# A change to a kernel

A Trainium2 kernel in Tile for eight cores. Each change is traced through the code before it is run; then its result is given, and at the end why.

## The inputs

From the reference program:

~~~python
D_MODEL = 2048
BATCH = 1
SEQ = 256
DEPTH = 1
N_META = 16
ATTN_HEADS = 8
ATTN_HEAD_DIM = 128
D_ATTN = ATTN_HEADS * ATTN_HEAD_DIM
D_SSM = D_MODEL // 2
SSM_GROUP = 16
SSM_GROUPS = D_SSM // SSM_GROUP
SSM_STATE = 64
D_FF = 5632
CONV_WIDTH = 3
Q_BLOCK = 128
EPS = 1e-6
IN_SPLITS = [D_ATTN, D_ATTN, D_ATTN, ATTN_HEADS, D_SSM, D_MODEL, D_MODEL]
N_IN = sum(IN_SPLITS)
IN_OFFSETS = [int(o) for o in np.cumsum(IN_SPLITS)[:-1]]
kernel_name = "hybrid_s5_forgetting_attn_convffn"
_drawn_inputs = setup_float32
def setup_float32(seed: int = 0) -> dict:
    key = jax.random.key(0)
    ks = jax.random.split(key, 24)
    nrm = lambda k, s, sc: jax.random.normal(k, s, jnp.float32) * sc
    Dp = DEPTH
    n_idx = jnp.arange(SSM_STATE, dtype=jnp.float32)
    return {
        "x": nrm(ks[0], (BATCH, SEQ, D_MODEL), 1.0),
        "meta": nrm(ks[1], (N_META, D_MODEL), 1.0),
        "g_mix": 1.0 + nrm(ks[2], (Dp, D_MODEL), 0.01),
        "w_in": nrm(ks[3], (Dp, D_MODEL, N_IN), D_MODEL ** -0.5),
        "b_f": jax.random.uniform(ks[4], (Dp, ATTN_HEADS), jnp.float32, 1.0, 6.0),
        "lam_re": -0.5 + nrm(ks[5], (Dp, SSM_GROUPS, SSM_STATE), 0.01),
        "lam_im": math.pi * n_idx + nrm(ks[6], (Dp, SSM_GROUPS, SSM_STATE), 0.01),
        "log_dt": jax.random.uniform(ks[7], (Dp, SSM_GROUPS), jnp.float32, math.log(1e-3), math.log(1e-1)),
        "b_re": nrm(ks[8], (Dp, SSM_GROUPS, SSM_STATE, SSM_GROUP), (2 * SSM_GROUP) ** -0.5),
        "b_im": nrm(ks[9], (Dp, SSM_GROUPS, SSM_STATE, SSM_GROUP), (2 * SSM_GROUP) ** -0.5),
        "c_re": nrm(ks[10], (Dp, SSM_GROUPS, SSM_GROUP, SSM_STATE), (2 * SSM_STATE) ** -0.5),
        "c_im": nrm(ks[11], (Dp, SSM_GROUPS, SSM_GROUP, SSM_STATE), (2 * SSM_STATE) ** -0.5),
        "d_skip": nrm(ks[12], (Dp, D_SSM), 1.0),
        "w_glu": nrm(ks[13], (Dp, D_SSM, 2 * D_MODEL), D_SSM ** -0.5),
        "w_attn_o": nrm(ks[14], (Dp, D_ATTN, D_MODEL), D_ATTN ** -0.5),
        "w_out": nrm(ks[15], (Dp, D_MODEL, D_MODEL), D_MODEL ** -0.5),
        "g_ffn": 1.0 + nrm(ks[16], (Dp, D_MODEL), 0.01),
        "w_up": nrm(ks[17], (Dp, D_MODEL, 2 * D_FF), D_MODEL ** -0.5),
        "conv_w": nrm(ks[18], (Dp, CONV_WIDTH, D_FF), CONV_WIDTH ** -0.5),
        "conv_b": nrm(ks[19], (Dp, D_FF), 0.01),
        "w_down": nrm(ks[20], (Dp, D_FF, D_MODEL), D_FF ** -0.5),
        "g_final": 1.0 + nrm(ks[21], (D_MODEL,), 0.01),
    }
def setup_float32(seed=0):
    import zlib
    import numpy as np
    out = dict(_drawn_inputs(seed))
    spreads = {}
    factors = {'g_mix': 8.0,
     'lam_re': 64.0,
     'lam_im': 38.68,
     'log_dt': 38.832,
     'b_re': 54.008,
     'b_im': 53.864,
     'c_re': 54.44,
     'c_im': 54.864,
     'g_ffn': 32.797,
     'conv_b': 45.794,
     'g_final': 30.56}
    for name, (base, spread) in spreads.items():
        noise = np.random.default_rng([zlib.crc32(name.encode()), seed]).standard_normal(out[name].shape)
        drawn = base * np.exp(spread * noise) if base else spread * noise
        out[name] = __import__('jax').numpy.asarray(drawn.astype(out[name].dtype))
    for name, factor in factors.items():
        out[name] = (out[name] * factor).astype(out[name].dtype)
    return out
def setup_inputs():
    return {k: jnp.asarray(v).astype(jnp.bfloat16) for k, v in setup_float32(0).items()}
~~~

## The kernel

This version passes the check below. Parts that the changes do not touch are left out, as marked.

~~~python
import math
from concourse import mybir
import concourse.bass as bass
BF = mybir.dt.bfloat16
F32 = mybir.dt.float32
AF = mybir.ActivationFunctionType
OP = mybir.AluOpType
AX = mybir.AxisListType
GR = [list(range(8))]
ALL = ("core_a", "core_b", "hbm")
L = 272
T0 = 14
NT = 258
NU = 256
D = 2048
EPS = 1e-6
MAGIC = 12582912.0
TWO_PI = 2.0 * math.pi
# ... lines 19 to 40 left out
def kernel(tc, ins, outs):
    nc = tc.nc
    V, S, G, T, SY = nc.vector, nc.scalar, nc.gpsimd, nc.tensor, nc.sync
# ... lines 44 to 47 left out
    w_up = ins["w_up"][0]
# ... lines 49 to 51 left out
    with (
        tc.manual_schedule(),
        tc.sbuf_pool(name="wts", bufs=1) as wp,
        tc.sbuf_pool(name="cst", bufs=1) as cp,
        tc.sbuf_pool(name="act", bufs=1) as ap,
        tc.sbuf_pool(name="tmp", bufs=2) as tp,
        tc.psum_pool(name="pacc", bufs=7) as pa,
        tc.psum_pool(name="pss", bufs=1) as pss,
    ):
        def psum(name, dt=F32, shape=None):
            return pa.tile(shape or [128, 512], dt, name=name, tag="pa")
        table = S.preload_act_table_set
        act = S.activation
        Yr = ap.tile([128, 8, NT], BF, name="Yr")
        Or = ap.tile([128, 8, NT], BF, name="Or")
        Mr = [ap.tile([128, 8, 260], BF, name=f"Mr{j}") for j in range(2)]
        Hr = [ap.tile([128, 8, 260], BF, name=f"Hr{j}") for j in range(2)]
        SSr = [ap.tile([8, 130], F32, name=f"SSr{j}") for j in range(2)]
        xT = ap.tile([128, 16, L], BF, name="xT")
        Ar = [Yr[:, :, 0:NU], Or[:, :, 0:NU], Mr[0][:, :, 0:NU], Mr[1][:, :, 0:NU]]
        Ar += [xT[:, 0:8, 0:NU], xT[0:64, 8:16, 0:NU]]
        recvs = [Yr, Or, *Mr, *Hr, *SSr, xT]
        with tc.collective(replica_groups=GR, shared_outs=[r[:] for r in recvs], sems=16) as cc:
            sems = iter(cc.sems)
            def bcast(dst, src, pat="R p f -> S p R f"):
                sem = next(sems)
                inc = cc.remote_dma_broadcast_einops(dst, src, remote_sem=sem, repeat=pat)
                cc.wait_inc(sem, inc, acquire=[dst])
            X = [ap.tile([128, D], BF, name=f"X{b}") for b in range(2)]
            SY.dma_start(out=X[0][:], in_=x[0:128, :])
            SY.dma_start(out=X[1][:], in_=x[128:256, :])
            ldt = cp.tile([8, 1], BF, name="ldt")
            S.dma_start(out=ldt[:], in_=ins["log_dt"][0].rearrange("(g o) -> g o", o=1))
            lam = cp.tile([8, 2, 64], BF, name="lam")
            S.dma_start(out=lam[:, 0, :], in_=ins["lam_re"][0])
            S.dma_start(out=lam[:, 1, :], in_=ins["lam_im"][0])
            rows = cp.tile([16, 128], BF, name="rows")
            S.dma_start(out=rows[:], in_=ins["g_mix"][0].rearrange("(k p) -> k p", p=128))
            Xm = Mr[0][0:16].rearrange("p r f -> p (r f)")[:, 0:D]
            S.dma_start(out=Xm, in_=ins["meta"][:, :])
            xm8 = cp.tile([128, 256], BF, name="xm8")
            S.dma_start(out=xm8[:], in_=ins["meta"][:, :].rearrange("t (c f) -> (t c) f", f=256))
            table("natural_log_exp_and_others")
            pid = SY.partition_id()
            def wslice(w, off, n):
                return w[:, bass.ds(pid * n + off, n)].rearrange("(k p) n -> p k n", p=128)
            Wuk = wp.tile([128, 16, 256], BF, name="Wuk", tag="t1")
            Wu, Wk = Wuk[:, :, 0:128], Wuk[:, :, 128:256]
            SY.dma_start(out=Wu, in_=wslice(w_in, 3080, 128))
            SY.dma_start(out=Wk, in_=wslice(w_in, 1024, 128))
            Wqv = wp.tile([128, 16, 257], BF, name="Wqv", tag="t2")
            Wq, Wv = Wqv[:, :, 0:128], Wqv[:, :, 128:257]
            SY.dma_start(out=Wq, in_=wslice(w_in, 0, 128))
            SY.dma_start(out=Wv[:, :, 0:128], in_=wslice(w_in, 2048, 128))
            SY.dma_start(out=Wv[:, :, 128:129], in_=wslice(w_in, 3072, 1))
            bfc = cp.tile([128, 1], BF, name="bfc")
            bff = cp.tile([128, 1], F32, name="bff")
            SY.dma_start(out=bfc[:], in_=ins["b_f"][0:1, 0:1].to_broadcast([128, 1]))
            Wa = wp.tile([128, 16, 256], BF, name="Wa", tag="wa")
            SY.dma_start(out=Wa[:], in_=wslice(w_in, 4104, 256))
            Wb = wp.tile([128, 16, 256], BF, name="Wb", tag="wb")
            SY.dma_start(out=Wb[:], in_=wslice(w_in, 6152, 256))
            Wo = wp.tile([128, 8, 256], BF, name="Wo")
            SY.dma_start(out=Wo[:], in_=ins["w_attn_o"][0].rearrange("(k p) n -> p k n", p=128))
            onesf = cp.tile([128, 128], F32, name="onesf")
            V.memset(onesf[:], 1.0)
            onesL = cp.tile([128, L], BF, name="onesL")
# ... lines 119 to 121 left out
            G.affine_select(out=idf[:], in_=onesf[:], compare_op=OP.is_equal, fill=0.0, base=0, pattern=[[-1, 128]], channel_multiplier=1)
# ... lines 123 to 125 left out
            G.dma_start(out=brow[:, 0], in_=ins["b_re"][0].rearrange("g p c -> p g c"))
            G.dma_start(out=brow[:, 1], in_=ins["b_im"][0].rearrange("g p c -> p g c"))
            crow = cp.tile([128, 2, 64], BF, name="crow")
            G.dma_start(out=crow[:, 0], in_=ins["c_re"][0].rearrange("g c p -> (g c) p"))
            G.dma_start(out=crow[:, 1], in_=ins["c_im"][0].rearrange("g c p -> (g c) p"))
            ti = cp.tile([128, L], F32, name="ti")
            G.iota(ti[:], pattern=[[1, L]], base=0, channel_multiplier=0, allow_small_or_imprecise_dtypes=True)
            gmask = cp.tile([128, 8], BF, name="gmask")
            gm1 = cp.tile([128, 8], BF, name="gm1")
            G.affine_select(out=gm1[:], in_=onesL[:, 0:8], compare_op=OP.is_ge, fill=0.0, base=0, pattern=[[-16, 8]], channel_multiplier=1)
            G.affine_select(out=gmask[:], in_=gm1[:], compare_op=OP.is_ge, fill=0.0, base=15, pattern=[[16, 8]], channel_multiplier=-1)
            msel = cp.tile([128, 16], F32, name="msel")
            ms1 = cp.tile([128, 16], F32, name="ms1")
            G.affine_select(out=ms1[:], in_=onesf[:, 0:16], compare_op=OP.is_ge, fill=0.0, base=0, pattern=[[-8, 16]], channel_multiplier=1)
            G.affine_select(out=msel[:], in_=ms1[:], compare_op=OP.is_ge, fill=0.0, base=7, pattern=[[8, 16]], channel_multiplier=-1)
            epsc = cp.tile([128, 1], F32, name="epsc")
            V.memset(epsc[:], EPS)
            hpi = cp.tile([128, 1], F32, name="hpi")
            V.memset(hpi[:], math.pi / 2)
# ... lines 145 to 148 left out
            ss = cp.tile([128, 3], F32, name="ss")
            V.memset(ss[:], 1.0)
            fz = cp.tile([128, 3], F32, name="fz")
            V.memset(fz[:], 0.0)
            Utri = cp.tile([128, L], BF, name="Utri")
            G.affine_select(out=Utri[:], in_=onesL[:], compare_op=OP.is_ge, fill=0.0, base=0, pattern=[[1, L]], channel_multiplier=-1)
            cmask = cp.tile([128, 128], BF, name="cmask")
            G.affine_select(out=cmask[:], in_=zer[:], compare_op=OP.is_ge, fill=NEG, base=0, pattern=[[-1, 128]], channel_multiplier=1)
            W1 = ap.tile([128, 8 * 144], BF, name="W1", tag="W1")
            W2 = ap.tile([128, 8 * 144], BF, name="W2", tag="W2")
            G.memset(W1[:], 0.0)
            G.memset(W2[:], 0.0)
            gm = cp.tile([128, 16], F32, name="gm")
            pt = psum("pt", BF, [128, 16])
            T.transpose(pt[:], rows[:], idb[0:16, 0:16])
            V.tensor_copy(gm[:], pt[:])
            SY.dma_start(out=rows2[2:3, :], in_=ins["d_skip"][:, :])
            SY.dma_start(out=rows2[0:2, :], in_=ins["g_ffn"][0].rearrange("(k p) -> k p", p=128))
            cwf = ins["conv_w"][0].rearrange("j (a p) -> (j a) p", p=64)
            cbf = ins["conv_b"][0].rearrange("(a p) -> a p", p=64)
            SY.dma_start(out=rows2[3:36, 0:64], in_=cwf)
            SY.dma_start(out=rows2[3:35, 64:128], in_=cwf[1:33])
            SY.dma_start(out=rows2[36:47, 0:64], in_=cbf)
# ... lines 172 to 177 stand in the diff
            sc = cp.tile([8, 12, 64], F32, name="sc")
            lr, li = lam[:, 0, :], lam[:, 1, :]
            V.tensor_scalar(sc[:, 0], lr, dt[:], None, op0=OP.mult)
            V.tensor_scalar(sc[:, 1], li, dt[:], 1.0 / TWO_PI, op0=OP.mult, op1=OP.mult)
            V.tensor_scalar(sc[:, 2], sc[:, 1], MAGIC, MAGIC, op0=OP.add, op1=OP.subtract)
            th = prow[:, 0, 0]
            V.tensor_tensor(th, sc[:, 1], sc[:, 2], op=OP.subtract)
            mag = prow[:, 1, 0]
            act(mag, sc[:, 0], AF.Exp)
            V.tensor_copy(prow[:, 0, 1], th)
# ... lines 188 to 211 stand in the diff
            def x_tr(kk):
                px = psum("px", BF, [128, 2, L])
                for k in range(2):
                    for b, (o, n) in enumerate(TB):
                        T.transpose(px[:, k, o:o + n], XB[b][:, 128 * (2 * kk + k):128 * (2 * kk + k) + 128], idb[0:n, 0:n])
                PX.append(px)
            def x_hi(k):
                S.activation(xT[:, k, :], PX[k // 2][:, k % 2], AF.Copy, scale=gm[:, k:k + 1])
            def x_lo(k):
                V.scalar_tensor_tensor(xL[:, k, :], PX[k // 2][:, k % 2], gm[:, k:k + 1], xT[:, k, :], op0=OP.mult, op1=OP.subtract)
            rsl = cp.tile([128, 3], F32, name="rsl")
            rsc = cp.tile([128, 3], F32, name="rsc")
            R = cp.tile([128, L], F32, name="R")
            S12 = [ap.tile([128, 1032], BF, name=f"S{j}", tag=f"s{j}") for j in range(2)]
# ... lines 226 to 231 stand in the diff
                    PT = cp.tile([128, 4, 8], F32, name="PT")
                    pP = psum("pP", F32, [128, 4, 8])
                    for j in range(2):
                        T.transpose(pP[:, j, :], prow[:, j].rearrange("g a p -> g (a p)"), idf[0:8, 0:8])
# ... lines 236 to 241 stand in the diff
                        T.transpose(pB[:, j], brow[:, j].rearrange("p g c -> p (g c)"), idb[0:64, 0:64])
                    BT = cp.tile([128, 2, 2, 64], BF, name="BT")
                    V.tensor_copy(BT[:, 0], pB[:])
                    V.tensor_copy(BT[:, 1, 0], pB[:, 1])
                    V.tensor_scalar(BT[:, 1, 1], pB[:, 0], -1.0, None, op0=OP.mult)
                    expand(0)
                if kk == 3:
# ... lines 249 to 271 stand in the diff
                    dg = tp.tile([128, 128], F32, name="dg", tag="dg", bufs=3)
                    V.tensor_scalar(dg[0:n, 0:n], idf[0:n, 0:n], rsc[0:n, b:b + 1], None, op0=OP.mult)
                    T.matmul(pR[:, o:o + n], lhsT=onesf[0:n, :], rhs=dg[0:n, 0:n], start=True, stop=True)
                V.tensor_copy(R[:], pR[:, 0:L])
            stream = []
            def fill(n):
                while n > 0 and stream:
                    n -= stream.pop(0)()
            def proj(w, c0, n, t0, nt, done, fine=False):
                box = []
                def step(src, k, start, stop):
                    def go():
                        if start:
                            box.append(psum("ps"))
                        T.matmul(box[0][0:n, 0:nt], lhsT=w[:, k, c0:c0 + n], rhs=src[:, k, t0:t0 + nt], start=start, stop=stop)
                        if stop:
                            done(box[0])
                        return 1
                    return go
                a = [step(xT, k, k == 0, k == 15 and not fine) for k in range(16)]
                b = [step(xL, k, False, k == 15) for k in range(16)] if fine else []
                return a, b
            uT = ap.tile([128, L], BF, name="uT")
            PU = []
            stream += proj(Wu, 0, 128, 0, L, PU.append)[0]
            kT = ap.tile([128, 2, L], BF, name="kT")
            qT = ap.tile([128, 2, NT], BF, name="qT")
            def k_done(ps):
                kf = tp.tile([128, L], F32, name="kf", tag="tf", bufs=6)
# ... lines 301 to 325 stand in the diff
                def step(k):
                    def go():
                        if k == 0 and b == 0:
                            V.tensor_copy(bff[:], bfc[:])
                        if k == 0:
                            box.append(psum("pv"))
                        pv = box[0]
                        T.matmul(pv[0:n, 0:129], lhsT=xT[:, k, o:o + n], rhs=Wv[:, k, :], start=(k == 0), stop=(k == 15))
                        if k == 15:
                            S.activation(Vt[0:n, b], pv[0:n, 0:128], AF.Copy, scale=rsc[0:n, b:b + 1])
                            V.tensor_scalar(fz[0:n, b:b + 1], pv[0:n, 128:129], rsc[0:n, b:b + 1], bff[0:n], op0=OP.mult, op1=OP.add)
                        return 0.5
                    return go
# ... lines 339 to 352 stand in the diff
                p1 = psum("p1")
                p2 = psum("p2")
                T.matmul(p2[:, 0:L], lhsT=S12[1][:, g], rhs=uT[:], start=True, stop=True)
                T.matmul(p1[:, 0:L], lhsT=S12[0][:, g], rhs=uT[:], start=True, stop=True)
                p2s = tp.tile([128, L], BF, name="p2s", tag="tb", bufs=8)
                S.activation(p2s[:], p2[:, 0:L], AF.Copy)
                ra = tp.tile([128, L], F32, name="ra", tag="tf", bufs=6)
                rb = tp.tile([128, L], F32, name="rb", tag="tf", bufs=6)
                V.tensor_tensor(ra[:], p1[:, 0:L], COS[:, g], op=OP.mult)
                G.tensor_tensor(rb[:], p2s[:], SIN[:, g], op=OP.mult)
# ... lines 363 to 372 stand in the diff
                return gc
# ... lines 374 to 416 stand in the diff
                pP2 = psum("pP2", F32, [128, 2, 8])
                for j in range(2):
                    T.transpose(pP2[:, j, :], prow[:, 2 + j].rearrange("g a p -> g (a p)"), idf[0:8, 0:8])
                V.tensor_copy(PT[:, 2:4], pP2[:])
                pC = psum("pC", BF, [128, 2, 128])
# ... lines 422 to 435 stand in the diff
                V.scalar_tensor_tensor(lf[:, 0], fz[:], -1.0, fz[:], op0=OP.mult, op1=OP.min)
                act(lf[:, 1], lf[:, 0], AF.Exp)
                act(lf[:, 1], lf[:, 1], AF.Ln, bias=onesf[:, 0:1])
                V.tensor_scalar(lf[:, 2], fz[:], -1.0, 0.0, op0=OP.mult, op1=OP.max)
                V.tensor_tensor(lf[:, 3], lf[:, 1], lf[:, 2], op=OP.add)
                V.tensor_copy(hl[:, 0], lf[:, 3])
                V.tensor_tensor(hl[:, 1], lf[:, 3], hl[:, 0], op=OP.subtract)
            blocks = [(14, 2, 16), (16, 128, 144), (144, 128, 272)]
            order = (2, 1, 0)
            oT = ap.tile([128, NT], BF, name="oT")
            PSC, MX, PP = {}, {}, {}
            def scores():
                for qi in order:
                    q0, nq, nk = blocks[qi]
                    qs = q0 - T0
                    psc = PSC[qi] = psum("psc")
                    for a_, b_ in ((0, 0), (1, 0), (0, 1)):
                        T.matmul(psc[0:nq, 0:nk], lhsT=qT[:, a_, qs:qs + nq], rhs=kT[:, b_, 0:nk], start=(a_ + b_ == 0), stop=False)
                    T.matmul(psc[0:nq, nk - nq:nk], lhsT=idb[0:nq, 0:nq], rhs=cmask[0:nq, 0:nq], start=False, stop=False)
            def softmax_in():
                for qi in order:
# ... lines 457 to 459 left out
                    for b, o, n in kb:
                        for j in range(2):
                            T.matmul(psc[0:nq, o:nk], lhsT=hl[0:n, j, b:b + 1].to_broadcast([n, nq]), rhs=Utri[0:n, 0:nk - o], start=False, stop=(b == kb[-1][0] and j == 1))
                for qi in order:
                    q0, nq, nk = blocks[qi]
                    psc = PSC[qi]
                    mx = MX[qi] = tp.tile([128, 4], F32, name="mx", tag="mx", bufs=3)
                    V.reduce_max(mx[0:nq, 0:1], psc[0:nq, 0:nk], axis=AX.X)
                    V.tensor_scalar(mx[0:nq, 1:2], mx[0:nq, 0:1], -1.0, None, op0=OP.mult)
                    P = PP[qi] = tp.tile([128, L], BF, name="P", tag="tb", bufs=8)
                    act(P[0:nq, 0:nk], psc[0:nq, 0:nk], AF.Exp, bias=mx[0:nq, 1:2], accum_out=mx[0:nq, 2:3])
            def softmax_out(order):
                for qi in order:
                    q0, nq, nk = blocks[qi]
                    qs = q0 - T0
                    mx, P = MX[qi], PP[qi]
                    kb = [(b, o, n) for b, (o, n) in enumerate(TB) if o < nk]
                    V.reciprocal(mx[0:nq, 3:4], mx[0:nq, 2:3])
                    V.tensor_scalar(P[0:nq, 0:nk], P[0:nq, 0:nk], mx[0:nq, 3:4], None, op0=OP.mult)
                    pT = psum("pT", BF, [128, 3, 128])
                    PTs = tp.tile([128, 3, 128], BF, name="PTs", tag="PTs")
                    fill(10)
                    for b, o, n in kb:
                        T.transpose(pT[0:n, b, 0:nq], P[0:nq, o:o + n], idb[0:nq, 0:nq])
                    for b, o, n in kb:
                        S.activation(PTs[0:n, b, 0:nq], pT[0:n, b, 0:nq], AF.Copy)
                    fill(5)
                    po = psum("po")
                    for b, o, n in kb:
                        T.matmul(po[:, 0:nq], lhsT=Vt[0:n, b], rhs=PTs[0:n, b, 0:nq], start=(b == 0), stop=(b == kb[-1][0]))
                    iot = S.activation(oT[:, qs:qs + nq], po[:, 0:nq], AF.Copy)
                return iot
            GC = {}
            for g in range(8):
# ... lines 494 to 519 stand in the diff
            T.transpose(pt2[:], rows2[:], idb[0:64, 0:64])
            V.tensor_copy(dsk[:], pt2[:, 2:3])
            pc = cp.tile([128, 64], F32, name="pc")
            V.tensor_copy(pc[:], pt2[:])
            gffn, cw0, cb0 = 0, 3, 36
            yf = tp.tile([128, NT], F32, name="yf", tag="tf", bufs=6)
            V.scalar_tensor_tensor(yf[:], uT[:, T0:L], dsk[:], py[:, 0:NT], op0=OP.mult, op1=OP.add)
            yT = ap.tile([128, NT], BF, name="yT")
            table("gelu_apprx_tanh_and_others")
            igelu = act(yT[:], yf[:], AF.Gelu_apprx_tanh)
            bcast(Yr[:], yT[:])
            iot = softmax_out((1, 0))
            bcast(Or[:], oT[:])
# ... lines 533 to 539 stand in the diff
            xo = ap.tile([128, 2, 256], BF, name="xo")
            xo2 = ap.tile([2, 256], BF, name="xo2")
            SY.dma_start(out=xo[:], in_=x[:, bass.ds(pid * 256, 256)].rearrange("(b p) c -> p b c", p=128))
# ... lines 543 to 556 stand in the diff
            mT = [ap.tile([128, 2, n], BF, name=f"mT{h}") for h, (o, n) in enumerate(HALF)]
            def gemm(dst, w, c0, src, o, n):
                for j in range(2):
                    for k in range(8):
                        T.matmul(dst[:, j], lhsT=w[:, k, c0 + 128 * j:c0 + 128 * j + 128], rhs=src[:, k, o:o + n], start=(k == 0), stop=(k == 7))
            for h, (o, n) in enumerate(HALF):
                pyb = psum("pyb")[:, 0:2 * n].rearrange("p (j t) -> p j t", j=2)
                gemm(pyb, Wy, 256, Yr, o, n)
                syb = tp.tile([128, 2, n], BF, name="syb", tag="tb", bufs=8)
                act(syb[:], pyb, AF.Sigmoid)
                V.tensor_tensor(syb[:], syb[:], sga[:, :, o:o + n], op=OP.mult)
                pya = psum("pya")[:, 0:2 * n].rearrange("p (j t) -> p j t", j=2)
                gemm(pya, Wy, 0, Yr, o, n)
                t1 = tp.tile([128, 2, n], F32, name="t1", tag="tf", bufs=6)
                V.tensor_tensor(t1[:], pya, syb[:], op=OP.mult)
                pat = psum("pat")[:, 0:2 * n].rearrange("p (j t) -> p j t", j=2)
                gemm(pat, Wo, 0, Or, o, n)
                t2 = tp.tile([128, 2, n], F32, name="t2", tag="tf", bufs=6)
                V.tensor_tensor(t2[:], pat, sgb[:, :, o:o + n], op=OP.mult)
                V.tensor_tensor(mT[h][:], t1[:], t2[:], op=OP.add)
                bcast(Mr[h][:, :, 0:2 * n], mT[h][:].rearrange("p j t -> p (j t)"))
            xoT = ap.tile([128, 2, NT], BF, name="xoT")
            for j in range(2):
                pxo = psum("pxo", BF, [128, NT])
                T.transpose(pxo[:, 0:2], xo2[:, 128 * j:128 * j + 128], idb[0:2, 0:2])
                for b in range(2):
                    T.transpose(pxo[:, 2 + 128 * b:130 + 128 * b], xo[:, b, 128 * j:128 * j + 128], idb[:])
                V.tensor_copy(xoT[:, j], pxo[:])
            hT = ap.tile([128, 2, NT], F32, name="hT", tag="s0")
            hg = [ap.tile([128, 2, n], BF, name=f"hg{h}") for h, (o, n) in enumerate(HALF)]
            R2 = ap.tile([128, NT], F32, name="R2", tag="W1")
            table("natural_log_exp_and_others")
            sqs = []
            def hs_of(h, o, n):
                hs = tp.tile([128, 2, n], BF, name="hs", tag="tb", bufs=8)
                S.activation(hs[:], hT[:, :, o:o + n], AF.Square)
                return hs
            for h, (o, n) in enumerate(HALF):
                ph = psum("ph")[:, 0:2 * n].rearrange("p (j t) -> p j t", j=2)
                for j in range(2):
                    for r in range(8):
                        for jj in range(2):
                            T.matmul(ph[:, j], lhsT=Wt[:, 2 * r + jj, 128 * j:128 * j + 128], rhs=Mr[h][:, r, jj * n:jj * n + n], start=(jj == 0 and r == 0), stop=(jj == 1 and r == 7))
                V.tensor_tensor(hT[:, :, o:o + n], ph, xoT[:, :, o:o + n], op=OP.add)
                for j in range(2):
                    ihg = V.tensor_scalar(hg[h][:, j], hT[:, j, o:o + n], pc[:, gffn + j:gffn + j + 1], None, op0=OP.mult)
                bcast(Hr[h][:, :, 0:2 * n], hg[h][:].rearrange("p j t -> p (j t)"))
                sqs.append(hs_of(h, o, n))
            for h, (o, n) in enumerate(HALF):
                hs = sqs[h]
                psq = psum("psq")
                for j in range(2):
                    T.matmul(psq[:, 0:n], lhsT=ones, rhs=hs[:, j], start=(j == 0), stop=(j == 1))
                ssrow = tp.tile([1, 130], F32, name="ssrow", tag="tf", bufs=6)
                V.tensor_copy(ssrow[:, 0:n], psq[0:1, 0:n])
                bcast(SSr[h][:, 0:n], ssrow[:, 0:n], "R p f -> S (R p) f")
            hK = ap.tile([128, 2, 256], F32, name="hK", tag="s1")
            for b in range(2):
                phk = psum("phk")
                for j in range(2):
                    T.transpose(phk[:, 128 * j:128 * j + 128], hT[:, j, 2 + 128 * b:130 + 128 * b], idf[:])
                V.tensor_copy(hK[:, b], phk[:, 0:256])
            after(load_up(8)[0], ihg)
            Wmix = wp.tile([128, 16, 128], BF, name="Wmix")
            wdv = ins["w_down"][0].rearrange("(r f) n -> f r n", r=8)
            Wd = []
            for i, tag in enumerate(("t2", "wa", "wb")):
                t = wp.tile([128, 16, 257 if tag == "t2" else 256], BF, name=f"Wd{i}", tag=tag)
                for j in range(2):
                    Wd.append(t[0:128 if 2 * i + j < 5 else 64, 8 * j:8 * j + 8, 0:256])
            def load_down(i, gate):
                after(SY.dma_start(out=Wd[i], in_=wdv[128 * i:128 * i + Wd[i].shape[0]]), gate)
            def r2_chain():
                pR2 = psum("pR2")
                for h, (o, n) in enumerate(HALF):
                    T.matmul(pR2[:, o:o + n], lhsT=onesf[0:8, :], rhs=SSr[h][:, 0:n], start=True, stop=True)
                R2l = tp.tile([128, NT], F32, name="R2l", tag="tf", bufs=6)
                act(R2l[:], pR2[:, 0:NT], AF.Ln, scale=1.0 / D, bias=epsc[:])
                act(R2[:], R2l[:], AF.Exp, scale=-0.5)
                table("silu_and_others")
            def up(dst, lhs, h, u):
# ... lines 638 to 640 left out
                for jj in range(2):
                    for r in range(8):
                        T.matmul(dst[:, o:o + n - skip], lhsT=lhs(2 * r + jj), rhs=Hr[h][:, r, jj * n + skip:jj * n + n], start=(jj == 0 and r == 0), stop=(jj == 1 and r == 7))
            def wcol(i, u):
                if i == 5:
                    return lambda k: Wmix[:, k]
                t, c = (Wup[0], 128 * i) if i < 2 else (Wup[1], 128 * i - 256)
                return lambda k: t[:, k, u, c:c + 128]
            groups = [(0, 1), (2,), (3,), (4,), (5,)]
            for grp in groups:
                pgs = {}
                if grp == (4,):
                    for u in range(2):
                        G.tensor_copy(Wmix[:, :, 64 * u:64 * u + 64], Wup[1][:, :, u, 384:448])
                for h in range(2):
                    if h == 1 and grp == groups[0]:
                        r2_chain()
                    for i in grp:
                        for u in range(2 if i < 5 else 1):
                            if h == 0:
                                pgs[i, u] = psum(f"pu{u}")
                            up(pgs[i, u], wcol(i, u), h, u)
                for i in grp:
                    n = 128 if i < 5 else 64
                    gT = tp.tile([128, NT], BF, name="gT", tag="tb", bufs=8)
                    V.tensor_tensor(gT[:], pgs[i, 0][:, 0:NT], R2[:], op=OP.mult)
                    uu = tp.tile([128, NU], BF, name="uu", tag="tb", bufs=8)
                    c1 = tp.tile([128, NU], F32, name="c1", tag="tf", bufs=6)
                    cw = lambda j: pc[0:n, cw0 + 11 * j + 2 * i:cw0 + 11 * j + 2 * i + 1]
                    V.tensor_scalar(c1[0:n], gT[0:n, 2:NT], cw(2), pc[0:n, cb0 + 2 * i:cb0 + 2 * i + 1], op0=OP.mult, op1=OP.add)
                    V.scalar_tensor_tensor(c1[0:n], gT[0:n, 1:NT - 1], cw(1), c1[0:n], op0=OP.mult, op1=OP.add)
                    V.scalar_tensor_tensor(c1[0:n], gT[0:n, 0:NU], cw(0), c1[0:n], op0=OP.mult, op1=OP.add)
                    sl = tp.tile([128, NU], BF, name="sl", tag="tb", bufs=8)
                    act(sl[0:n], c1[0:n], AF.Silu)
                    if i < 5:
                        V.tensor_tensor(uu[:], pgs[i, 1][:, 0:NU], R2[:, 2:NT], op=OP.mult)
                    else:
                        S.activation(uu[0:64], gT[64:128, 2:NT], AF.Copy)
# ... lines 679 to 708 left out
~~~

## The check

Each version is built for the chip and then run in the instruction-level simulator with its race detector on. The run must end, and the outputs must be finite and agree with the reference within bounds. A version can fail by a data race, a semaphore race, a deadlock, NaN or inf, wrong values, a read of memory that it has not written, or a refusal by the build. The simulator fills memory that was never written with NaN and refuses most reads of bytes that still belong to an earlier tile. Tile gives a tile its slot at its first write; tiles of one tag take their slots in the order in which the code first writes them, while other ready work may be reordered; a deadlock over slots is found when the kernel is built. The race detector takes semaphore waits and drains, with what follows from them, as order. Queue order serves between TensorE's matmuls and transposes, except in the row-tile case below; on another engine it does not order a compute instruction's write after an earlier compute instruction's read, whatever the distance. It also counts as data races, when nothing orders them, two engines on one PSUM bank and 32-partition quadrant, reads included; two matmuls from different row tiles of one tiling mode into one bank and quadrant; and two Pool instructions in which different Q7 cores both read or both write the same 16 partitions, the cores being counted from each operand's start partition. A wait on an engine's compute instruction covers its earlier compute instructions. Most reads of SBUF or PSUM bytes last written under another tensor's name are refused, padding included.

## Change 1, to the kernel above

~~~diff
--- before.py
+++ after.py
@@ -172,6 +172,12 @@
             SY.dma_start(out=rows2[36:46, 64:128], in_=cbf[1:11])
             gfb = cp.tile([128, 256], BF, name="gfb")
             SY.dma_start(out=gfb[:], in_=ins["g_final"][:].rearrange("(o n) -> o n", o=1).to_broadcast([128, 256]))
+            cA = cp.tile([128, 2, 64], BF, name="cA")
+            cB = cp.tile([128, 2, 64], BF, name="cB")
+            G.tensor_copy(cA[:, 0], crow[:, 0])
+            G.tensor_scalar(cA[:, 1], crow[:, 1], -1.0, 1.0, op0=OP.mult, op1=OP.mult)
+            G.tensor_scalar(cB[:, 0], crow[:, 1], -1.0, 1.0, op0=OP.mult, op1=OP.mult)
+            G.tensor_scalar(cB[:, 1], crow[:, 0], -1.0, 1.0, op0=OP.mult, op1=OP.mult)
             dt = cp.tile([8, 1], F32, name="dt")
             act(dt[:], ldt[:], AF.Exp)
             prow = cp.tile([8, 4, 2, 64], F32, name="prow")
@@ -188,24 +194,19 @@
             V.tensor_copy(prow[:, 1, 1], mag)
             COS = ap.tile([128, 8, L], BF, name="COS")
             SIN = ap.tile([128, 8, L], BF, name="SIN")
-            turns = []
+            pre = wp.tile([128, 16, 2, 448], BF, name="pre", tag="wup1")
+            pre = pre[:].rearrange("p k u n -> p (k u n)")[:, 0:32 * L].bitcast(F32).rearrange("p (c s g t) -> p c s g t", c=4, s=2, g=2)
             def turn_a(c):
-                xt = tp.tile([128, 2, L], F32, name="xt", tag="xt", bufs=2)
                 for g in range(2):
-                    G.tensor_scalar(xt[:, g], ti[:], PT[:, 0, 2 * c + g:2 * c + g + 1], 1.0, op0=OP.mult, op1=OP.mult)
-                turns.append([xt])
+                    G.tensor_scalar(pre[:, c, 0, g], ti[:], PT[:, 0, 2 * c + g:2 * c + g + 1], 1.0, op0=OP.mult, op1=OP.mult)
             def turn_b(c):
-                rt = tp.tile([128, 2, L], F32, name="rt", tag="rt", bufs=2)
-                V.tensor_scalar(rt[:], turns[c][0][:], MAGIC, MAGIC, op0=OP.add, op1=OP.subtract)
-                turns[c].append(rt)
+                V.tensor_scalar(pre[:, c, 1], pre[:, c, 0], MAGIC, MAGIC, op0=OP.add, op1=OP.subtract)
             def turn_c(c):
-                xt, rt = turns[c]
-                G.tensor_tensor(xt[:], xt[:], rt[:], op=OP.subtract)
+                G.tensor_tensor(pre[:, c, 0], pre[:, c, 0], pre[:, c, 1], op=OP.subtract)
             def table_chunk(c):
-                xt, rt = turns[c]
-                S.activation(rt[:], xt[:], AF.Abs)
-                act(SIN[:, 2 * c:2 * c + 2], xt[:], AF.Sin, scale=TWO_PI)
-                act(COS[:, 2 * c:2 * c + 2], rt[:], AF.Sin, scale=-TWO_PI, bias=hpi[:])
+                S.activation(pre[:, c, 1], pre[:, c, 0], AF.Abs)
+                act(SIN[:, 2 * c:2 * c + 2], pre[:, c, 0], AF.Sin, scale=TWO_PI)
+                act(COS[:, 2 * c:2 * c + 2], pre[:, c, 1], AF.Sin, scale=-TWO_PI, bias=hpi[:])
             xL = ap.tile([128, 16, L], BF, name="xL", tag="xL")
             XB = [Xm, X[0], X[1]]
             PX = []
@@ -226,6 +227,11 @@
             S12 = [t[:, 0:1024].rearrange("p (g s) -> p g s", g=8) for t in S12]
             def expand(j):
                 G.tensor_tensor(S12[j], BT[:, j].rearrange("p a s -> p (a s)").unsqueeze(1).to_broadcast([128, 8, 128]), gmask[:].unsqueeze(2).to_broadcast([128, 8, 128]), op=OP.mult)
+            junk = [t[:].rearrange("p r f -> p (r f)")[:, 0:D] for t in (Hr[0], Hr[1])]
+            s8 = cp.tile([128, 1], F32, name="s8")
+            act(Mr[1][:, 0, 0:256], xm8[:], AF.Square, accum_out=s8[:])
+            def sq_x(b):
+                V.scalar_tensor_tensor(junk[b], X[b][:], 1.0, X[b][:], op0=OP.mult, op1=OP.mult, accum_out=ss[:, 1 + b:2 + b])
             for kk in range(8):
                 x_tr(kk)
                 if kk == 0:
@@ -236,6 +242,10 @@
                     V.tensor_copy(PT[:, 0:2], pP[:, 0:2])
                     turn_a(0)
                     turn_a(1)
+                    V.tensor_tensor(sc[:, 10:12], lam[:], lam[:], op=OP.mult)
+                    V.tensor_scalar(sc[:, 6], mag, 1.0, None, op0=OP.subtract)
+                    V.tensor_tensor(sc[:, 8], sc[:, 10], sc[:, 11], op=OP.add)
+                    V.reciprocal(sc[:, 8], sc[:, 8])
                 if kk == 1:
                     pB = psum("pB", BF, [128, 2, 64])
                     for j in range(2):
@@ -249,23 +259,27 @@
                     turn_b(0)
                     turn_b(1)
                     turn_c(0)
+                    turn_a(2)
                     expand(1)
                     turn_c(1)
+                    turn_a(3)
+                    turn_b(2)
+                    turn_c(2)
+                    sq_x(1)
+                    sq_x(0)
+                if kk == 2:
+                    pm8 = psum("pm8")
+                    T.matmul(pm8[0:16, 0:1], lhsT=msel[:], rhs=s8[:], start=True, stop=True)
+                    V.tensor_copy(ss[0:16, 0:1], pm8[0:16, 0:1])
                 x_hi(2 * kk)
                 x_hi(2 * kk + 1)
-                x_lo(2 * kk)
-                x_lo(2 * kk + 1)
-            junk, junk2 = [t[:].rearrange("p r f -> p (r f)")[:, 0:D] for t in (Hr[0], Hr[1])]
-            s8 = cp.tile([128, 1], F32, name="s8")
-            act(junk, X[0][:], AF.Square, accum_out=ss[:, 1:2])
-            act(Mr[1][:, 0, 0:256], xm8[:], AF.Square, accum_out=s8[:])
-            V.scalar_tensor_tensor(junk2, X[1][:], 1.0, X[1][:], op0=OP.mult, op1=OP.mult, accum_out=ss[:, 2:3])
-            def rms_a():
-                pm8 = psum("pm8")
-                T.matmul(pm8[0:16, 0:1], lhsT=msel[:], rhs=s8[:], start=True, stop=True)
-                V.tensor_copy(ss[0:16, 0:1], pm8[0:16, 0:1])
-                act(rsl[:], ss[:], AF.Ln, scale=1.0 / D, bias=epsc[:])
-                act(rsc[:], rsl[:], AF.Exp, scale=-0.5)
+                if kk < 4:
+                    x_lo(2 * kk)
+                    x_lo(2 * kk + 1)
+            turn_b(3)
+            turn_c(3)
+            act(rsl[:], ss[:], AF.Ln, scale=1.0 / D, bias=epsc[:])
+            act(rsc[:], rsl[:], AF.Exp, scale=-0.5)
             def rms_b():
                 pR = psum("pR")
                 for b, (o, n) in enumerate(TB):
@@ -301,25 +315,24 @@
                 V.tensor_tensor(kf[:], ps[:, 0:L], R[:], op=OP.mult)
                 S.activation(kT[:, 0], kf[:], AF.Copy)
                 V.tensor_tensor(kT[:, 1], kf[:], kT[:, 0], op=OP.subtract)
+            QD = []
             def q_done(ps):
+                QD.append(1)
                 qf = tp.tile([128, NT], F32, name="qf", tag="tf", bufs=6)
                 V.scalar_tensor_tensor(qf[:], ps[:, 0:NT], 128.0 ** -0.5, R[:, T0:L], op0=OP.mult, op1=OP.mult)
                 S.activation(qT[:, 0], qf[:], AF.Copy)
                 V.tensor_tensor(qT[:, 1], qf[:], qT[:, 0], op=OP.subtract)
             kh, kl = proj(Wk, 0, 128, 0, L, k_done, True)
             qh, ql = proj(Wq, 0, 128, T0, NT, q_done, True)
+            fill(12)
+            rms_b()
             stream += kh + qh
-            fill(28)
-            rms_a()
-            fill(14)
-            rms_b()
+            fill(4)
             V.tensor_tensor(uT[:], PU[0][:, 0:L], R[:], op=OP.mult)
             table("trig_and_small")
-            table_chunk(0)
             act(sc[:, 3], th, AF.Sin, scale=TWO_PI)
             act(sc[:, 4], th, AF.Sin, scale=math.pi)
-            stream += kl + ql
-            fill(6)
+            table_chunk(0)
             Vt = ap.tile([128, 3, 128], BF, name="Vt")
             def v_steps(b, o, n):
                 box = []
@@ -339,14 +352,15 @@
                 return [step(k) for k in range(16)]
             for b, (o, n) in enumerate(TB):
                 stream += v_steps(b, o, n)
+            stream += kl + ql
             sga = ap.tile([128, 2, NT], BF, name="sga")
             sgb = ap.tile([128, 2, NT], BF, name="sgb")
             tgs = []
             for w in (Wa, Wb):
-                tg = tp.tile([128, 2, L], F32, name="tg", tag="xt")
+                tg = tp.tile([128, 2, NT], F32, name="tg", tag="tg")
                 tgs.append(tg)
                 for j in range(2):
-                    stream += proj(w, 128 * j, 128, T0, NT, lambda ps, tg=tg, j=j: V.tensor_tensor(tg[:, j, 0:NT], ps[:, 0:NT], R[:, T0:L], op=OP.mult))[0]
+                    stream += proj(w, 128 * j, 128, T0, NT, lambda ps, tg=tg, j=j: V.tensor_tensor(tg[:, j], ps[:, 0:NT], R[:, T0:L], op=OP.mult))[0]
             py = pss.tile([128, 512], F32, name="py")
             RA = {}
             def scan_in(g):
@@ -363,10 +377,8 @@
                 G.tensor_tensor(ra[:], ra[:], rb[:], op=OP.add)
                 RA[g] = ra
             def scan_mid(g):
-                some(3)
                 gs = tp.tile([128, L], BF, name="gs", tag="tb", bufs=8)
                 V.tensor_tensor_scan(gs[:], PT[:, 1, g:g + 1].to_broadcast([128, L]), RA[g][:], 0.0, op0=OP.mult, op1=OP.add)
-                some(2)
                 gc = tp.tile([128, 2, L], BF, name="gc", tag="gc", bufs=4)
                 V.tensor_tensor(gc[:, 0], gs[:], COS[:, g], op=OP.mult)
                 V.tensor_tensor(gc[:, 1], gs[:], SIN[:, g], op=OP.mult)
@@ -374,43 +386,34 @@
             def scan_out(g, gc):
                 T.matmul(py[:, 0:NT], lhsT=W1[:, 128 * g:128 * g + 128], rhs=gc[:, 0, T0:L], start=(g == 0), stop=False)
                 T.matmul(py[:, 0:NT], lhsT=W2[:, 128 * g:128 * g + 128], rhs=gc[:, 1, T0:L], start=False, stop=(g == 7))
-            scan_in(0)
-            scan_in(1)
-            turn_a(2)
-            turn_b(2)
-            turn_c(2)
-            table_chunk(1)
-            cA = cp.tile([128, 2, 64], BF, name="cA")
-            cB = cp.tile([128, 2, 64], BF, name="cB")
             nr, aim = sc[:, 6], sc[:, 7]
+            zz = sc[:, 9:11]
             todo = [
-                lambda: V.tensor_copy(cA[:, 0], crow[:, 0]),
-                lambda: V.tensor_scalar(cA[:, 1], crow[:, 1], -1.0, None, op0=OP.mult),
-                lambda: V.tensor_scalar(cB[:, 0], crow[:, 1], -1.0, None, op0=OP.mult),
-                lambda: V.tensor_scalar(cB[:, 1], crow[:, 0], -1.0, None, op0=OP.mult),
-                lambda: V.tensor_tensor(sc[:, 8], lr, lr, op=OP.mult),
-                lambda: V.tensor_tensor(sc[:, 9], li, li, op=OP.mult),
-                lambda: V.tensor_tensor(sc[:, 8], sc[:, 8], sc[:, 9], op=OP.add),
-                lambda: V.reciprocal(sc[:, 8], sc[:, 8]),
-                lambda: V.tensor_scalar(sc[:, 6], mag, 1.0, None, op0=OP.subtract),
                 lambda: V.tensor_tensor(sc[:, 5], sc[:, 4], sc[:, 4], op=OP.mult),
+                lambda: V.tensor_tensor(aim, mag, sc[:, 3], op=OP.mult),
                 lambda: V.tensor_tensor(sc[:, 5], sc[:, 5], mag, op=OP.mult),
-                lambda: V.scalar_tensor_tensor(sc[:, 6], sc[:, 5], -2.0, sc[:, 6], op0=OP.mult, op1=OP.add),
-                lambda: V.tensor_tensor(sc[:, 7], mag, sc[:, 3], op=OP.mult),
-                lambda: V.tensor_tensor(sc[:, 9], nr, lr, op=OP.mult),
-                lambda: V.tensor_tensor(sc[:, 10], aim, li, op=OP.mult),
-                lambda: V.tensor_tensor(sc[:, 9], sc[:, 9], sc[:, 10], op=OP.add),
-                lambda: V.tensor_tensor(prow[:, 2, 0], sc[:, 9], sc[:, 8], op=OP.mult),
-                lambda: V.tensor_tensor(sc[:, 11], aim, lr, op=OP.mult),
-                lambda: V.tensor_tensor(sc[:, 10], nr, li, op=OP.mult),
-                lambda: V.tensor_tensor(sc[:, 11], sc[:, 11], sc[:, 10], op=OP.subtract),
-                lambda: V.tensor_tensor(prow[:, 3, 0], sc[:, 11], sc[:, 8], op=OP.mult),
+                lambda: V.scalar_tensor_tensor(nr, sc[:, 5], -2.0, nr, op0=OP.mult, op1=OP.add),
+                lambda: V.tensor_tensor(sc[:, 0:2], sc[:, 6:8], lam[:], op=OP.mult),
+                lambda: V.tensor_tensor(sc[:, 2], nr, li, op=OP.mult),
+                lambda: V.tensor_tensor(sc[:, 3], aim, lr, op=OP.mult),
+                lambda: V.tensor_tensor(sc[:, 9], sc[:, 0], sc[:, 1], op=OP.add),
+                lambda: V.tensor_tensor(sc[:, 10], sc[:, 3], sc[:, 2], op=OP.subtract),
+                lambda: V.tensor_tensor(prow[:, 2:4, 0], zz, sc[:, 8:9].to_broadcast([8, 2, 64]), op=OP.mult),
                 lambda: V.tensor_copy(prow[:, 2:4, 1], prow[:, 2:4, 0]),
             ]
+            lows = [lambda k=k: x_lo(k) for k in range(8, 16)]
+            todo = [f for i in range(11) for f in (todo[i:i + 1] + lows[i:i + 1])]
             def some(n):
                 for _ in range(min(n, len(todo))):
                     todo.pop(0)()
-            fill(4)
+            some(7)
+            scan_in(0)
+            fill(8)
+            some(4)
+            scan_in(1)
+            fill(8)
+            some(8)
+            table_chunk(1)
             CT = cp.tile([128, 2, 8, 16], F32, name="CT")
             za = cp.tile([128, 4, 8, 16], F32, name="za")
             def out_proj():
@@ -422,14 +425,12 @@
                 T.transpose(pC[:, 0], cA[:].rearrange("q a p -> q (a p)"), idb[:])
                 T.transpose(pC[:, 1], cB[:].rearrange("q a p -> q (a p)"), idb[:])
                 S.activation(CT[:].rearrange("p a g c -> p a (g c)"), pC[:], AF.Copy)
-                zre = PT[:, 2, :].unsqueeze(2).to_broadcast([128, 8, 16])
-                zim = PT[:, 3, :].unsqueeze(2).to_broadcast([128, 8, 16])
-                V.tensor_tensor(za[:, 0], CT[:, 0], zre, op=OP.mult)
-                V.tensor_tensor(za[:, 1], CT[:, 1], zim, op=OP.mult)
-                V.tensor_tensor(za[:, 2], CT[:, 1], zre, op=OP.mult)
-                V.tensor_tensor(za[:, 3], CT[:, 0], zim, op=OP.mult)
-                V.tensor_tensor(W1[:].rearrange("p (g x) -> p g x", x=144)[:, :, 0:16], za[:, 0], za[:, 1], op=OP.add)
-                V.tensor_tensor(W2[:].rearrange("p (g x) -> p g x", x=144)[:, :, 0:16], za[:, 2], za[:, 3], op=OP.subtract)
+                zre = PT[:, 2, :].unsqueeze(1).unsqueeze(3).to_broadcast([128, 2, 8, 16])
+                zim = PT[:, 3, :].unsqueeze(1).unsqueeze(3).to_broadcast([128, 2, 8, 16])
+                V.tensor_tensor(za[:, 0:2], CT[:], zre, op=OP.mult)
+                V.tensor_tensor(za[:, 2:4], CT[:], zim, op=OP.mult)
+                V.tensor_tensor(W1[:].rearrange("p (g x) -> p g x", x=144)[:, :, 0:16], za[:, 0], za[:, 3], op=OP.add)
+                V.tensor_tensor(W2[:].rearrange("p (g x) -> p g x", x=144)[:, :, 0:16], za[:, 1], za[:, 2], op=OP.subtract)
             lf = cp.tile([128, 4, 3], F32, name="lf")
             hl = cp.tile([128, 2, 3], BF, name="hl")
             def log_f():
@@ -494,26 +495,24 @@
                 GC[g] = scan_mid(g)
                 if g == 0:
                     table_chunk(2)
-                    turn_a(3)
-                    turn_b(3)
-                    turn_c(3)
-                if g == 2:
+                if g == 1:
                     table_chunk(3)
                     table("natural_log_exp_and_others")
                 if g + 2 < 8:
                     scan_in(g + 2)
-                if g == 3:
-                    some(100)
+                if g == 1:
                     out_proj()
                 if g == 5:
+                    while stream and not QD:
+                        fill(1)
                     log_f()
                     scores()
-                fill(11)
+                fill(14)
                 if g == 6:
                     softmax_in()
                 if g == 7:
                     softmax_out((2,))
-                for o in {4: (0, 1, 2), 5: (3, 4), 6: (5,), 7: (6, 7)}.get(g, ()):
+                for o in {2: (0, 1, 2)}.get(g, (g,) if g > 2 else ()):
                     scan_out(o, GC[o])
             dsk = cp.tile([128, 1], F32, name="dsk")
             pt2 = psum("pt2", BF, [128, 64])
@@ -533,7 +532,15 @@
             table("sigmoid_and_others")
             fill(1000)
             for tg, dst in zip(tgs, (sga, sgb)):
-                act(dst[:], tg[:, :, 0:NT], AF.Sigmoid)
+                act(dst[:], tg[:], AF.Sigmoid)
+            def upslice(c0, n, u):
+                return w_up[:, bass.ds(pid * 704 + c0 + 5632 * u, n)].rearrange("(k p) n -> p k n", p=128)
+            Wup = []
+            for c0, n in ((0, 256), (256, 448)):
+                t = wp.tile([128, 16, 2, n], BF, name=f"Wup{c0}", tag="wup0" if c0 == 0 else "wup1")
+                Wup.append(t)
+            for u in range(2):
+                SY.dma_start(out=Wup[0][:, :, u], in_=upslice(0, 256, u))
             Wy = ap.tile([128, 8, 544], BF, name="Wy", tag="xL")
             SY.dma_start(out=Wy[:, :, 0:256], in_=wslice(w_glu, 0, 256))
             SY.dma_start(out=Wy[:, :, 256:512], in_=wslice(w_glu, 2048, 256))
@@ -543,14 +550,6 @@
             SY.dma_start(out=xo2[:], in_=ins["meta"][14:16, bass.ds(pid * 256, 256)])
             Wt = wp.tile([128, 16, 256], BF, name="Wt", tag="t1")
             SY.dma_start(out=Wt[:], in_=ins["w_out"][0].rearrange("(k p) n -> p k n", p=128))
-            def upslice(c0, n, u):
-                return w_up[:, bass.ds(pid * 704 + c0 + 5632 * u, n)].rearrange("(k p) n -> p k n", p=128)
-            Wup = []
-            for c0, n in ((0, 256), (256, 448)):
-                t = wp.tile([128, 16, 2, n], BF, name=f"Wup{c0}")
-                Wup.append(t)
-            for u in range(2):
-                SY.dma_start(out=Wup[0][:, :, u], in_=upslice(0, 256, u))
             def load_up(k0):
                 return [SY.dma_start(out=Wup[1][:, k0:k0 + 8, u], in_=upslice(256, 448, u)[:, k0:k0 + 8]) for u in range(2)]
             after(load_up(0)[0], iot)
~~~

### Trace

1. Hunks in order.
- cA/cB move from V to G, ahead of `dt`.
- `pre`, a `wp` tile on tag `wup1`, replaces the `xt`/`rt` tiles.
- `junk`, `s8` and `sq_x` move ahead of the kk loop, and X[0]'s square sum goes from S to V.
- kk 0 gains sc[6], sc[8] and sc[10:12]; kk 2 gains pm8; kk 3 gains turns and squares.
- x_lo(8..15) is deferred, so four px banks stay live longer.
- `rms_b` moves between two fills, and `QD` is added.
- kl/ql go behind v_steps.
- tg gets its own tag, width NT.
- todo is rewritten and interleaved with the lows.
- out_proj uses 4-D operands and now runs at g==1; table_chunk(3) moves to g==1; scan_out starts at g==2.
- Wup tiles get tags, and Wup[0] loads earlier.

2. cA/cB: are the bytes written first, and are the operands legal? `crow` comes from two G DMAs printed earlier, and Tile makes the wait. Operands are SBUF bf16 [128,64] starting at partition 0, so every Q7 core serves the same partitions of each instruction. Multiplying by -1 and then 1 is exact. Readers are the pC transposes much later.

3. `pre`: 16·2·448 = 14336 bf16 = 28672 bytes. The slice 32·272 = 8704 bf16 gives 4352 fp32 = 4·2·2·272, as the rearrange needs. Wup256 has the same shape and one slot, so no space is added; xt/rt leave `tp` (8704 bytes) and tg adds 2·2064. Does Wup[1] land on live data? Its first write is `load_up(0)`, traced after table_chunk(3) at g==1, the last reader of `pre`, so the slot's release orders it. Both load_up(0) and load_up(8) write Wup[1] under its own name before `up` reads it.

4. Turns, by engine. G: ta0, ta1, expand0, tc0, ta2, expand1, tc1, ta3, tc2, then tc3. V: tb0, tb1, tb2, sq1, sq0, later tb3. tc0 waits for tb0, which waits for ta0; tb2 waits for ta2, which stands after tc0; tc2 waits for tb2. Every wait points backward, so no cycle forms. Chunk c writes only pre[:, c], and `Abs` overwrites pre[:, c, 1] after tc(c) read it, which Tile's WAR tracking covers.

5. The squares: `junk[b]` is Hr[b], a target of remote writes. Can a peer's broadcast meet the local write? Hr arrives after a peer has Mr, whose mT needs this core's Yr, and Yr depends on rsc, which reads ss from both sq_x. The Mr[1] scratch is chained through s8, pm8 and ss likewise. Each accum_out is a column of fp32 `ss`, preset to 1.0, with the form already used for X[1]. pm8 reads s8, which S wrote before the loop, and msel. At `act(rsl[:], ss[:]` all three columns are written.

6. PSUM, seven `pa` slots. By kk 3: px0, pP, px1, pB, px2, pm8, px3, seven tiles. px4, px5, px6 and px7 need four free slots, and px0, freed by x_lo(0) and x_lo(1), pP, px1 and pB are all evacuated before. After the loop px4..px7 hold four. `fill(12)` opens PU (5), pR is 6, and R's copy frees it. PE's rms_b waits for dg on V, which waits for rsc on S and for tb3 on G; none waits on later PE work. `fill(4)` finishes u's 16 steps, and uT frees PU.

7. Is the four-bank hold ever closed by a wait behind it? todo has 11 + 8 = 19 entries. some(7): t0 l8 t1 l9 t2 l10 t3, so px4 is free. scan_in(0) adds p1/p2, making 3 + 2 = 5. fill(8) opens kh (6). some(4): l11 t4 l12 t5 frees px5. scan_in(1) needs two more with px6, px7 and kh held: 5 even after evacuation, 7 even before. some(8) runs the rest: 7 + 4 + 8 = 19. No bank is awaited from a later instruction.

8. Does kl read xL before it is written? After the two fills kh is exhausted (16). The stream is then qh 16, v 24 units, kl 16, ql 16, tg 64. The lows are all issued before the loop, so kl comes after them. kh and qh banks stay open together (2), plus one pv, p1/p2, and pP2/pC at g==1: at most 7 and normally fewer. No other matmul enters those two banks, so their partial sums survive.

9. fill(14): g 0..4 consume 70 units; QD needs 72. At g==5 the `while stream and not QD` loop runs the remainder, so kT, qT and fz are written before log_f and scores. At that point psc 3, p1/p2 2 and ps 1 make 6. The tg steps finish by fill(1000), before the sigmoid reads both j halves in full.

10. todo algebra. t4: sc0 = nr·lr, sc1 = aim·li, overwriting values whose readers (mag, th) finished. t5: sc2 = nr·li. t6: sc3 = aim·lr, after t1 read sc3. t7 adds 0 and 1; t8 is sc3 − sc2; t9 multiplies by sc8. These equal the old prow[2] and prow[3]. sc8 took its inputs from sc10/sc11 at kk 0, before t8 reuses sc10. aim (t1) and nr (t3) precede t4.

11. out_proj: za0 = CT0·zre, za1 = CT1·zre, za2 = CT0·zim, za3 = CT1·zim. W1 = za0 + za3 and W2 = za1 − za2 match the old forms. zre has free steps 0, 1, 0 with counts 2, 8, 16: three free dims, within the 3-D patterns the Trainium skill's DVE operand page names for tensor-tensor. prow[2:4] is complete before its transposes.

12. Scan order. scan_in(0,1) follows chunk 0; scan_in(2) at g 0 follows chunk 1; scan_in(4) at g 2 follows chunk 2; scan_in(6) at g 4 follows chunk 3. Only Copy runs on S between the Sin chunks, and the Ln/Exp set is loaded before log_f. scan_out(0..2) at g 2 follows out_proj at g 1. gc has four slots: gc3 is the fourth, and gc4 waits for scan_out(0), already issued on PE. py keeps start at g 0 and stop at g 7.

13. Wup[0] has tag `wup0` alone, so its earlier DMA waits on no earlier tile of its slot. `upslice` and pid are defined before use.

14. Weighing: no fault found. The riskiest new access is the shared `wup1` slot together with the long-held px banks. The slot is closed by `load_up(0)` standing after table_chunk(3), and the banks by some(7), some(4) and some(8) issuing every x_lo before the loop. The forecast is that the version passes.

Verdict before the run: it passes the check (chance of passing: 83 in 100).

### Result

The version passed the check.

## Why change 1 passed

A near version read memory that it had not written, or went out of bounds:

~~~text
concourse.bass_interp.WorkerFailure: Worker process crashed during simulation: 1 (exit code 1), 2 (exit code 1), 3 (exit code 1), 4 (exit code 1), 5 (exit code 1), 6 (exit code 1), 7 (exit code 1), 8 (exit code 1)
Worker 1 raised RuntimeError: Attempt to read data for sbuf tensor qT_368 (id: 70) accessed memory that's uninitialized
(The other workers' errors are in this exception's `raised`, and on stderr.)
~~~

From that version to this one:

~~~diff
--- before.py
+++ after.py
@@ -316,5 +316,7 @@
                 S.activation(kT[:, 0], kf[:], AF.Copy)
                 V.tensor_tensor(kT[:, 1], kf[:], kT[:, 0], op=OP.subtract)
+            QD = []
             def q_done(ps):
+                QD.append(1)
                 qf = tp.tile([128, NT], F32, name="qf", tag="tf", bufs=6)
                 V.scalar_tensor_tensor(qf[:], ps[:, 0:NT], 128.0 ** -0.5, R[:, T0:L], op0=OP.mult, op1=OP.mult)
@@ -502,7 +504,9 @@
                     out_proj()
                 if g == 5:
+                    while stream and not QD:
+                        fill(1)
                     log_f()
                     scores()
-                fill(13)
+                fill(14)
                 if g == 6:
                     softmax_in()
~~~

The easiest place to break was the read of `qT` in `scores()`, which is traced at `g == 5`, while `q_done` writes `qT` only when the last matmul of `ql` leaves `stream`. From the code, 72 units precede that moment once the two `fill(8)` calls have used up `kh`: qh 16, v 24 (48 steps of 0.5), kl 16, ql 16. `fill(14)` at g 0 to 4 takes 70, so two ql steps remain. The lines `while stream and not QD:` and `fill(1)` run exactly those two; `QD.append(1)` in `q_done` ends the loop.

The near version had `fill(13)` and neither the list nor the loop. Five trips take 65, seven ql steps remain, `q_done` has not run, and `scores()` is traced with `qT` unwritten. Its message says so: `Attempt to read data for sbuf tensor qT_368 (id: 70) accessed memory that's uninitialized`. `fill(14)` alone would still fall two steps short by this count (not run). The rule, from the code with the checker's stated refusal: the closures write in the order in which `stream` is popped, so the producer must be popped before its reader is traced.

On a chip. No chip run of this version is shown, and a pass in the simulator leaves that open.

The trace in hindsight. The forecast was right. Step 9 decided it: its 70 against 72 recounts correctly, and it names the `while stream and not QD` loop as what runs the rest. Step 14 ranks the `wup1` slot and the px banks as riskiest, though the near version's message points to step 9's place.

Step 6 is false where it says "for tb3 on G": `turn_b` is `V.tensor_scalar(pre[:, c, 1], ...)`, so tb3 runs on V, ahead of dg, and itself waits for ta3 on G. ta3 waits on no later PE work, so the conclusion stands. Step 5's "Each accum_out is a column of fp32 `ss`" holds only for the two in `sq_x`: the `act` over `xm8` has `accum_out=s8[:]`, a tile of its own, which reaches `ss` through pm8, as the step's next sentence has it.

Step 3's order for `load_up(0)` rests on the release of the `wup1` slot; what the line `after(load_up(0)[0], iot)` adds cannot be read here, since the definition of `after` is not printed. The passing run settles the doubts about the `wup1` slot, the banks and the scratch in Hr and Mr for the checker.

To carry over. When matmul steps are queued as closures and drained by counted fills, sum the units queued ahead of each reader against the fills that run before it. Check for a line that drains until the producer has run when the sum falls short.
